# Column order of the pooling layer's projection weights: the group-order tuple and the prefetch of the first weight block

A Trainium2 kernel in Tile, reviewed for correctness before it was run.

## The reference

~~~python
import math
import jax, jax.numpy as jnp
from jax import lax
import numpy as np
D_MODEL = 1024
BATCH = 1
SEQ = 1024
DEPTH = 2
N_HEADS = 16
N_KV_HEADS = 4
HEAD_DIM = 64
GROUP = N_HEADS // N_KV_HEADS
ATTN_WIDTH = N_HEADS * HEAD_DIM
KV_WIDTH = N_KV_HEADS * HEAD_DIM
WINDOW = 128
BLOCK = 128
ATTN_IN = 2 * ATTN_WIDTH + 2 * KV_WIDTH
POOL_WIDTH = D_MODEL
POOL_WINDOWS = (2, 4, 8, 16)
N_POOL_GROUPS = len(POOL_WINDOWS)
POOL_GC = POOL_WIDTH // N_POOL_GROUPS
POOL_IN = 2 * POOL_WIDTH
N_MIXERS = 2
N_A = (DEPTH + 1) // 2
N_B = DEPTH // 2
EPS = 1e-6
def rmsnorm(x, g):
    xf = x.astype(jnp.float32)
    y = xf * lax.rsqrt(jnp.mean(xf * xf, axis=-1, keepdims=True) + EPS)
    return (y * g.astype(jnp.float32)).astype(x.dtype)
def swa_with_sinks(q, k, v, sinks):
    B, S = q.shape[0], q.shape[1]
    nb = S // BLOCK
    qb = q.reshape(B, nb, BLOCK, N_KV_HEADS, GROUP, HEAD_DIM)
    def band(t):
        tb = t.reshape(B, nb, BLOCK, N_KV_HEADS, HEAD_DIM)
        prev = jnp.pad(tb, ((0, 0), (1, 0), (0, 0), (0, 0), (0, 0)))[:, :-1]
        return jnp.concatenate([prev, tb], axis=2)
    kc, vc = band(k), band(v)
    s = jnp.einsum('bnqhgd,bnkhd->bnhgqk', qb, kc).astype(jnp.float32)
    s = s * (1.0 / math.sqrt(HEAD_DIM))
    qi = jnp.arange(BLOCK)[:, None]
    kj = jnp.arange(2 * BLOCK)[None, :]
    diff = qi + BLOCK - kj
    in_band = (diff >= 0) & (diff < WINDOW)
    not_pad = (jnp.arange(nb)[:, None, None] > 0) | (kj[None] >= BLOCK)
    valid = in_band[None] & not_pad
    s = jnp.where(valid[None, :, None, None], s, -jnp.inf)
    sink = sinks.astype(jnp.float32).reshape(N_KV_HEADS, GROUP)[:, :, None, None]
    m = jnp.maximum(jnp.max(s, axis=-1, keepdims=True), sink)
    p = jnp.exp(s - m)
    denom = jnp.sum(p, axis=-1, keepdims=True) + jnp.exp(sink - m)
    p = (p / denom).astype(v.dtype)
    o = jnp.einsum('bnhgqk,bnkhd->bnqhgd', p, vc)
    return o.reshape(B, S, ATTN_WIDTH)
def attn_layer(h, w_in, sinks, w_out):
    B, S, _ = h.shape
    proj = h @ w_in
    q, k, v, z = jnp.split(proj, [ATTN_WIDTH, ATTN_WIDTH + KV_WIDTH, ATTN_WIDTH + 2 * KV_WIDTH], axis=-1)
    q = q.reshape(B, S, N_KV_HEADS, GROUP, HEAD_DIM)
    k = k.reshape(B, S, N_KV_HEADS, HEAD_DIM)
    v = v.reshape(B, S, N_KV_HEADS, HEAD_DIM)
    o = swa_with_sinks(q, k, v, sinks)
    return (o * jax.nn.silu(z)) @ w_out
def multiscale_pool(u):
    B, S, _ = u.shape
    uf = u.astype(jnp.float32).reshape(B, S, N_POOL_GROUPS, POOL_GC)
    cs = jnp.pad(jnp.cumsum(uf, axis=1), ((0, 0), (1, 0), (0, 0), (0, 0)))
    outs = []
    for gi, w in enumerate(POOL_WINDOWS):
        c = cs[:, :, gi]
        lower = jnp.pad(c[:, :S + 1 - w], ((0, 0), (w - 1, 0), (0, 0)))
        count = jnp.minimum(jnp.arange(1, S + 1), w).astype(jnp.float32)[None, :, None]
        outs.append((c[:, 1:] - lower) / count - uf[:, :, gi])
    return jnp.stack(outs, axis=2).astype(u.dtype)
def pool_layer(h, w_in, w_mix, scale, w_out):
    B, S, _ = h.shape
    u, z = jnp.split(h @ w_in, [POOL_WIDTH], axis=-1)
    p = multiscale_pool(u)
    m = jnp.einsum('bsgc,gcd->bsgd', p, w_mix).reshape(B, S, POOL_WIDTH) * scale
    return (m * jax.nn.silu(z)) @ w_out
def first_inputs(seed: int = 0) -> dict:
    key = jax.random.key(seed)
    ks = jax.random.split(key, 12)
    out_scale = 1.0 / math.sqrt(2.0 * DEPTH)
    x = jax.random.normal(ks[0], (BATCH, SEQ, D_MODEL), jnp.float32)
    norm_g = 1.0 + 0.05 * jax.random.normal(ks[1], (DEPTH, D_MODEL), jnp.float32)
    attn_w_in = jax.random.normal(ks[2], (N_A, D_MODEL, ATTN_IN), jnp.float32) * D_MODEL ** -0.5
    attn_sinks = 0.5 * jax.random.normal(ks[3], (N_A, N_HEADS), jnp.float32)
    attn_w_out = jax.random.normal(ks[4], (N_A, ATTN_WIDTH, D_MODEL), jnp.float32) * ATTN_WIDTH ** -0.5 * out_scale
    pool_w_in = jax.random.normal(ks[5], (N_B, D_MODEL, POOL_IN), jnp.float32) * D_MODEL ** -0.5
    pool_w_mix = jax.random.normal(ks[6], (N_B, N_POOL_GROUPS, POOL_GC, POOL_GC), jnp.float32) * POOL_GC ** -0.5
    pool_scale = 1.0 + 0.1 * jax.random.normal(ks[7], (N_B, POOL_WIDTH), jnp.float32)
    pool_w_out = jax.random.normal(ks[8], (N_B, POOL_WIDTH, D_MODEL), jnp.float32) * POOL_WIDTH ** -0.5 * out_scale
    final_g = 1.0 + 0.05 * jax.random.normal(ks[9], (D_MODEL,), jnp.float32)
    return {"x": x, "norm_g": norm_g, "attn_w_in": attn_w_in, "attn_sinks": attn_sinks,
            "attn_w_out": attn_w_out, "pool_w_in": pool_w_in, "pool_w_mix": pool_w_mix,
            "pool_scale": pool_scale, "pool_w_out": pool_w_out, "final_g": final_g}
def first_block(x, norm_g, attn_w_in, attn_sinks, attn_w_out, pool_w_in, pool_w_mix,
              pool_scale, pool_w_out, final_g):
    for i in range(DEPTH):
        h = rmsnorm(x, norm_g[i])
        j = i // N_MIXERS
        if i % N_MIXERS == 0:
            y = attn_layer(h, attn_w_in[j], attn_sinks[j], attn_w_out[j])
        else:
            y = pool_layer(h, pool_w_in[j], pool_w_mix[j], pool_scale[j], pool_w_out[j])
        x = x + y.astype(x.dtype)
    return rmsnorm(x, final_g)
DEPTH_2 = 1
GRID_W = 64
N_META = 16
NA_HEADS = 8
NA_HEAD_DIM = 64
NA_WIDTH = NA_HEADS * NA_HEAD_DIM
NA_WIN_H = 8
NA_WIN_W = 16
HG_HEADS = 4
HG_DK = 128
HG_DV = 128
HG_KDIM = HG_HEADS * HG_DK
HG_VDIM = HG_HEADS * HG_DV
HG_CHUNK = 16
D_FF = 4 * D_MODEL
IN_SPLIT = (NA_WIDTH, NA_WIDTH, NA_WIDTH,
            HG_KDIM, HG_KDIM, HG_KDIM, HG_VDIM, HG_VDIM,
            D_MODEL, D_MODEL)
IN_COLS = sum(IN_SPLIT)
def rms_norm(x, g):
    xf = x.astype(jnp.float32)
    y = xf * lax.rsqrt(jnp.mean(xf * xf, axis=-1, keepdims=True) + EPS)
    return (y * g.astype(jnp.float32)).astype(x.dtype)
def split_cols(a):
    outs, off = [], 0
    for n in IN_SPLIT:
        outs.append(a[..., off:off + n])
        off += n
    return outs
def neighbourhood_attention(q, k, v, rpb):
    B, L, H, dh = q.shape
    T = L - N_META
    rows = T // GRID_W
    kh = min(NA_WIN_H, rows)
    scale = dh ** -0.5
    qm, km, vm = q[:, :N_META], k[:, :N_META], v[:, :N_META]
    qg = q[:, N_META:].reshape(B, rows, GRID_W, H, dh)
    kg = k[:, N_META:].reshape(B, rows, GRID_W, H, dh)
    vg = v[:, N_META:].reshape(B, rows, GRID_W, H, dh)
    r = jnp.arange(rows)
    row_start = jnp.clip(r - kh // 2, 0, rows - kh)
    row_idx = row_start[:, None] + jnp.arange(kh)[None, :]
    k_blk = kg[:, row_idx]
    v_blk = vg[:, row_idx]
    s_win = jnp.einsum('brchd,brjwhd->bhrcjw', qg, k_blk).astype(jnp.float32) * scale
    c = jnp.arange(GRID_W)
    col_start = jnp.clip(c - NA_WIN_W // 2, 0, GRID_W - NA_WIN_W)
    in_win = (c[None, :] >= col_start[:, None]) & (c[None, :] < col_start[:, None] + NA_WIN_W)
    dr = row_idx - r[:, None]
    dc = jnp.clip(c[None, :] - c[:, None], -(NA_WIN_W - 1), NA_WIN_W - 1)
    bias = rpb.astype(jnp.float32)[:, dr[:, None, :, None] + NA_WIN_H - 1,
                                   dc[None, :, None, :] + NA_WIN_W - 1]
    s_win = jnp.where(in_win[:, None, :], s_win + bias[None], -1e30)
    s_meta = jnp.einsum('brchd,bmhd->bhrcm', qg, km).astype(jnp.float32) * scale
    s = jnp.concatenate([s_win.reshape(B, H, rows, GRID_W, kh * GRID_W), s_meta], axis=-1)
    p = jax.nn.softmax(s, axis=-1).astype(v.dtype)
    p_win = p[..., :kh * GRID_W].reshape(B, H, rows, GRID_W, kh, GRID_W)
    p_meta = p[..., kh * GRID_W:]
    o_grid = (jnp.einsum('bhrcjw,brjwhd->brchd', p_win, v_blk)
              + jnp.einsum('bhrcm,bmhd->brchd', p_meta, vm)).reshape(B, T, H, dh)
    s_mm = jnp.einsum('bmhd,bnhd->bhmn', qm, km).astype(jnp.float32) * scale
    p_mm = jax.nn.softmax(s_mm, axis=-1).astype(v.dtype)
    o_meta = jnp.einsum('bhmn,bnhd->bmhd', p_mm, vm)
    return jnp.concatenate([o_meta, o_grid], axis=1)
def chunk_scan(q, k, v, log_f):
    B, L, H, dk = q.shape
    dv = v.shape[-1]
    n = L // HG_CHUNK
    def to_chunks(a):
        return a.reshape(B, n, HG_CHUNK, H, a.shape[-1]).transpose(1, 0, 3, 2, 4)
    tri = jnp.tril(jnp.ones((HG_CHUNK, HG_CHUNK), dtype=bool))
    def step(S, inp):
        qi, ki, vi, gi = inp
        b = jnp.cumsum(gi, axis=-2)
        o_inter = jnp.einsum('bhtk,bhkv->bhtv', qi * jnp.exp(b), S)
        diff = jnp.where(tri[:, :, None], b[..., :, None, :] - b[..., None, :, :], -jnp.inf)
        A = jnp.einsum('bhtk,bhsk,bhtsk->bhts', qi, ki, jnp.exp(diff))
        o_intra = jnp.einsum('bhts,bhsv->bhtv', A, vi)
        b_last = b[..., -1:, :]
        S_new = (jnp.exp(b_last[..., 0, :])[..., None] * S
                 + jnp.einsum('bhsk,bhsv->bhkv', ki * jnp.exp(b_last - b), vi))
        return S_new, o_inter + o_intra
    S0 = jnp.zeros((B, H, dk, dv), jnp.float32)
    _, o = lax.scan(step, S0, (to_chunks(q), to_chunks(k), to_chunks(v), to_chunks(log_f)))
    return o.transpose(1, 0, 3, 2, 4).reshape(B, L, H, dv)
def hgrn2_branch(q, z_fwd, z_bwd, i, g, lb, gain):
    B, L, _ = q.shape
    dtype = q.dtype
    def heads(a, d):
        return a.astype(jnp.float32).reshape(B, L, HG_HEADS, d)
    qh = jax.nn.silu(heads(q, HG_DK))
    vh = heads(i, HG_DV)
    def gates(z, lb_dir):
        lb_h = lb_dir.reshape(HG_HEADS, HG_DK)
        log_f = jnp.logaddexp(jnp.log(lb_h), jnp.log1p(-lb_h) + jax.nn.log_sigmoid(heads(z, HG_DK)))
        return -jnp.expm1(log_f), log_f
    k_f, lf_f = gates(z_fwd, lb[0])
    k_b, lf_b = gates(z_bwd, lb[1])
    rev = lambda a: jnp.flip(a, axis=1)
    o = chunk_scan(qh, k_f, vh, lf_f) + rev(chunk_scan(rev(qh), rev(k_b), rev(vh), rev(lf_b)))
    o = o * lax.rsqrt(jnp.mean(o * o, axis=-1, keepdims=True) + EPS)
    o = o.reshape(B, L, HG_VDIM) * gain.astype(jnp.float32) * jax.nn.silu(g.astype(jnp.float32))
    return o.astype(dtype)
def second_inputs(seed: int = 0) -> dict:
    key = jax.random.key(seed)
    ks = jax.random.split(key, 14)
    f32 = jnp.float32
    nrm = lambda k, shape, s: jax.random.normal(k, shape, f32) * s
    return {
        "x": nrm(ks[0], (BATCH, SEQ, D_MODEL), 1.0),
        "meta_tokens": nrm(ks[1], (N_META, D_MODEL), 1.0),
        "w_in": nrm(ks[2], (DEPTH_2, D_MODEL, IN_COLS), D_MODEL ** -0.5),
        "w_na_out": nrm(ks[3], (DEPTH_2, NA_WIDTH, D_MODEL), NA_WIDTH ** -0.5),
        "w_hg_out": nrm(ks[4], (DEPTH_2, HG_VDIM, D_MODEL), HG_VDIM ** -0.5),
        "w_o": nrm(ks[5], (DEPTH_2, D_MODEL, D_MODEL), D_MODEL ** -0.5),
        "w_up": nrm(ks[6], (DEPTH_2, D_MODEL, D_FF), D_MODEL ** -0.5),
        "w_down": nrm(ks[7], (DEPTH_2, D_FF, D_MODEL), D_FF ** -0.5),
        "norm_mix": 1.0 + nrm(ks[8], (DEPTH_2, D_MODEL), 0.05),
        "norm_mlp": 1.0 + nrm(ks[9], (DEPTH_2, D_MODEL), 0.05),
        "norm_final": 1.0 + nrm(ks[10], (D_MODEL,), 0.05),
        "hg_norm": 1.0 + nrm(ks[11], (DEPTH_2, HG_VDIM), 0.05),
        "na_rpb": nrm(ks[12], (DEPTH_2, NA_HEADS, 2 * NA_WIN_H - 1, 2 * NA_WIN_W - 1), 0.1),
        "hg_lb_logits": nrm(ks[13], (2, DEPTH_2 + 1, HG_KDIM), 0.5),
    }
def second_block(x, meta_tokens, w_in, w_na_out, w_hg_out, w_o, w_up, w_down,
              norm_mix, norm_mlp, norm_final, hg_norm, na_rpb, hg_lb_logits):
    B = x.shape[0]
    h = jnp.concatenate([jnp.broadcast_to(meta_tokens.astype(x.dtype)[None], (B, N_META, D_MODEL)), x], axis=1)
    L = h.shape[1]
    lb_all = jnp.cumsum(jax.nn.softmax(hg_lb_logits.astype(jnp.float32), axis=1), axis=1)
    for l in range(DEPTH_2):
        a = rms_norm(h, norm_mix[l])
        (q_na, k_na, v_na, q_hg, z_f, z_b, i_hg, g_hg, gate_na, gate_hg) = split_cols(a @ w_in[l])
        hd = lambda t: t.reshape(B, L, NA_HEADS, NA_HEAD_DIM)
        y_na = neighbourhood_attention(hd(q_na), hd(k_na), hd(v_na), na_rpb[l]).reshape(B, L, NA_WIDTH) @ w_na_out[l]
        y_hg = hgrn2_branch(q_hg, z_f, z_b, i_hg, g_hg, lb_all[:, l], hg_norm[l]) @ w_hg_out[l]
        mix = jax.nn.sigmoid(gate_na) * y_na + jax.nn.sigmoid(gate_hg) * y_hg
        h = h + mix @ w_o[l]
        m = rms_norm(h, norm_mlp[l])
        h = h + jnp.square(jax.nn.relu(m @ w_up[l])) @ w_down[l]
    h = rms_norm(h, norm_final)
    return h[:, N_META:]
def setup_inputs(seed=0):
    out = dict(first_inputs(seed))
    for name, value in second_inputs(seed + 1).items():
        if name != "x":
            out[name + "_2"] = value
    return out
def reference(
    x, norm_g, attn_w_in, attn_sinks, attn_w_out, pool_w_in, pool_w_mix, pool_scale, pool_w_out,
    final_g, meta_tokens_2, w_in_2, w_na_out_2, w_hg_out_2, w_o_2, w_up_2, w_down_2, norm_mix_2,
    norm_mlp_2, norm_final_2, hg_norm_2, na_rpb_2, hg_lb_logits_2,
):
    x = first_block(
        x, norm_g, attn_w_in, attn_sinks, attn_w_out, pool_w_in, pool_w_mix, pool_scale,
        pool_w_out, final_g,
    )
    return second_block(
        x, meta_tokens_2, w_in_2, w_na_out_2, w_hg_out_2, w_o_2, w_up_2, w_down_2, norm_mix_2,
        norm_mlp_2, norm_final_2, hg_norm_2, na_rpb_2, hg_lb_logits_2,
    )
_drawn_inputs = setup_inputs
def setup_inputs(seed=0):
    import zlib
    import numpy as np
    out = dict(_drawn_inputs(seed))
    spreads = {}
    factors = {'attn_sinks': 8.0, 'hg_norm_2': 3.246, 'na_rpb_2': 8.0, 'hg_lb_logits_2': 3.477}
    for name, (base, spread) in spreads.items():
        noise = np.random.default_rng([zlib.crc32(name.encode()), seed]).standard_normal(out[name].shape)
        drawn = base * np.exp(spread * noise) if base else spread * noise
        out[name] = __import__('jax').numpy.asarray(drawn.astype(out[name].dtype))
    for name, factor in factors.items():
        out[name] = (out[name] * factor).astype(out[name].dtype)
    return out
~~~

## The kernel before

This version gave wrong values:

~~~text
output 0 (1, 1024, 1024): relative error 2.053e-01 (under 2e-2 is asked for); farthest at (0, 469, 200): 0.03195241466164589 for 1.332279920578003
~~~

Parts that the change does not touch are left out, as marked.

~~~python
import itertools
from contextlib import ExitStack
import concourse.bass as bass
import concourse.tile as tile
from concourse import mybir
from concourse.masks import make_identity
from concourse._compat import with_exitstack
F32 = mybir.dt.float32
F32R = mybir.dt.float32r
BF16 = mybir.dt.bfloat16
U8 = mybir.dt.uint8
I32 = mybir.dt.int32
AF = mybir.ActivationFunctionType
ALU = mybir.AluOpType
AX = mybir.AxisListType
PSUM = bass.MemoryType.PSUM
P = 128
T = 1024
D = 1024
NT = T // P
KT = D // P
NM = 16
TM = T + NM
EPS = 1e-6
NEG = -1e30
def fused_kernel(tc, a, out, stop=None, dbg=None):
# ... lines 27 to 33 left out
    const = ctx.enter_context(tc.tile_pool(name="const", bufs=1))
    small = ctx.enter_context(tc.tile_pool(name="small", bufs=6))
    wpool = ctx.enter_context(tc.tile_pool(name="wpool", bufs=3))
    xt = ctx.enter_context(tc.tile_pool(name="xt", bufs=1))
    ident = const.tile([P, P], F32, name="ident")
    make_identity(nc, ident)
    warm = const.tile([P, 1], F32, name="warm")
    nc.vector.memset(warm, 0.0)
    nc.scalar.activation(out=warm, in_=warm, func=AF.Exp)
    def load_w(*parts):
        raw = wpool.tile([P, 1024], F32, name="wraw", bufs=3)
# ... lines 45 to 47 left out
    def split_w(view, shape, cut=1):
# ... lines 49 to 51 left out
        hi = wpool.tile([P, 1024], F32R, name="whi")
        lo = wpool.tile([P, 1024], F32R, name="wlo")
# ... lines 54 to 65 left out
    def cols(w, c0):
        return (lambda r: r.rearrange("p (k c) -> p k c", k=KT), w[:, c0:c0 + P].rearrange("(k p) c -> p k c", p=P))
    def w_cols(w, c0):
        raw = load_w(cols(w, c0))
        return split_w(raw.rearrange("p (k c) -> p k c", k=KT), [KT, P])
# ... lines 71 to 105 left out
    def small3(c):
        return [small.tile([P, c], F32, name=f"{v}{c}", bufs=6 if c in (1, 4) else 1) for v in ("hx", "r", "w")]
# ... lines 108 to 113 left out
    def rnorm(src, n, pool, tag="junk", rows=P, **kw):
        junk = pool.tile([P, 1024], BF16, name=tag, **kw)
        ss = small.tile([P, 1], F32, name="ss")
        nc.scalar.activation(out=junk[:rows, :src.shape[-1]], in_=src, func=AF.Square, accum_out=ss[:rows])
        return rsqrt(ss, n, rows)
    class XT:
# ... lines 120 to 122 left out
        def at(self, k, sl):
            i = int(sl.start >= self.cut)
            assert i or sl.stop <= self.cut
            if i not in self.h:
                self.h[i] = xt.tile([P, KT, 512 if i else 528], F32R, name=f"xh{i}")
                self.l[i] = xt.tile([P, KT, 512 if i else 528], F32R, name=f"xl{i}")
# ... lines 129 to 144 left out
    def pieces_fm(ps_pool, xx, w, evac, cs=slice(0, T), cut=1):
        got, kn = [], KT // cut
        def one(sl, i):
# ... lines 148 to 150 left out
            if i == 0:
                got[1:] = [ps_pool.tile([P, 512], F32, name="mm")]
# ... lines 153 to 165 left out
    def bank():
        return psm.tile([P, 512], F32, name="mm")
# ... lines 168 to 174 left out
    def load_w11(w, c=0, qs=(0, 2)):
        return load_d([wpool.tile([P, 1024], F32, name="wraw", bufs=3).rearrange("p (k c) -> p k c", k=2)
# ... lines 177 to 184 left out
    def split_b(b_):
        res = []
        for i in range(2):
            hi, lo = [wpool.tile([P, 1024], F32R, name=n).rearrange("p (k c) -> p k c", k=2) for n in ("whi", "wlo")]
# ... lines 189 to 200 left out
    def split_a(tag, parts):
        return split_into(xt.tile([P, KT, 512], F32R, name=tag), parts)
    def split_group(view, n):
        hv, lv = [wpool.tile([P, 1024], F32R, name=m)[:, :n * P].rearrange("p (k c) -> p k c", k=n)
# ... lines 205 to 243 left out
    def project_pairs(w, col, npr, xx, sh, gcol, rows, a11, a12, stage, raw_tile, opened, res, w0, scaled, NF):
# ... lines 245 to 257 left out
        def raw():
            return wpool.tile([P, 1024], F32, name="wraw", bufs=3).rearrange("p (k c) -> p k c", k=KT)
# ... lines 260 to 271 left out
        def split_first(p):
            r_ = load_w(cols(w, col(p, 0))).rearrange("p (k c) -> p k c", k=KT)
            hv, lv = [wpool.tile([P, 1024], F32R, name=m).rearrange("p (k c) -> p k c", k=KT) for m in ("whi", "wlo")]
# ... lines 275 to 331 left out
            c22 = res.copy(p, "22", c_)
            g = split_group(r2, KT)
            n2 = load_raw(p + 2, 1)
            product(b_, "S3", [v[:, LO] for v in g], False)
            res.add(p, "22", c22, b_)
            if p + 1 >= NF:
                ready[p + 1] = added[0].ins
            product(c_, "S4", [v[:, HI] for v in g], False)
            res.add(p, "12", c12, c_)
            g = split_group(r1[:, HI], 4)
            n1 = load_raw(p + 2, 0)
            product(b_, "A22", g, False)
            res.last(p, b_)
            return n1, n2
        rs = {0: r0, 1: [load_raw(1, i) for i in range(2)]}
        for p in range(npr):
            res.start(p)
            rs[p + 2] = pair(p, *rs.pop(p))
    x = a["x"][0]
    lay = ExitStack()
    otp = lay.enter_context(tc.tile_pool(name="otp", bufs=1))
    ot = otp.tile([P, KT, T], F32, name="ot")
    for t in range(NT):
        nc.sync.dma_start(out=ot[:, t, :], in_=x[t * P:(t + 1) * P, :])
        if t == 3:
            wk0 = load_w(cols(a["attn_w_in"][0], 1024))
            wk1 = load_w(cols(a["attn_w_in"][0], 1024 + P))
    vecs = const.tile([P, 56], F32, name="vecs")
    g_attn, g_pool, c_scale = vecs[:, 0:8], vecs[:, 8:16], vecs[:, 16:24]
    g_mix, g_mlp = vecs[:, 24:32], vecs[:, 32:40]
    rfin = const.tile([P, NT], F32, name="rfin")
    lb = const.tile([P, 2, 2, 4], F32, name="lb")
    lm = const.tile([P, 2, 4], F32, name="lm")
    w_in, w_out = a["attn_w_in"][0], a["attn_w_out"][0]
    w_pin, w_mix, w_pout = a["pool_w_in"][0], a["pool_w_mix"][0], a["pool_w_out"][0]
    dram = ctx.enter_context(tc.tile_pool(name="dram", bufs=1, space=bass.MemoryType.DRAM))
    d_x1 = dram.tile([NT, P, D], F32, name="d_x1")
    d_m = {n: dram.tile([P, 4, 512], F32, name=f"d_m{n}") for n in ("A11", "A12", "A22", "S1", "S2", "S3", "S4")}
    def split_ot(cs, hfs, eng):
        for c in cs:
            for hf in hfs:
                sl = slice(hf * 512, hf * 512 + 512)
                split_evac(*oo.at(c, sl), ot[:, c, sl], eng)
    def out_weights(kp, ch):
        parts = []
        for k in range(2):
            c = kp * 2 + k
            for j in range(2):
                r0 = (8 * (c // 4) + 4 * j + c % 4) * 64
                parts.append((lambda r, j=j, k=k: r[64 * j:64 * j + 64, k * 512:(k + 1) * 512],
                              w_out[r0:r0 + 64, ch * 512:ch * 512 + 512]))
        raw = load_w(*parts)
        h, l = split_w(raw.rearrange("p (k c) -> p k c", k=2), [2, 512])
        return [(h[:, k, :], l[:, k, :]) for k in range(2)]
    def out_piece(ps_pool, kp, ws, dst, t):
        ps = ps_pool.tile([P, 512], F32, name="mm")
        tsl = slice(t * P, (t + 1) * P)
        mm3(ps, [(oo.at(kp * 2 + k, tsl), ws[k]) for k in range(2)])
        nc.vector.tensor_tensor(out=dst, in0=dst, in1=ps, op=ALU.add)
    with lay:
        with ExitStack() as ph:
            kv = ph.enter_context(tc.tile_pool(name="kv", bufs=1))
            qp = ph.enter_context(tc.tile_pool(name="qp", bufs=2))
            sp = ph.enter_context(tc.tile_pool(name="sp", bufs=3))
            SB = 3
            psm = ph.enter_context(tc.tile_pool(name="psm", bufs=6 - SB, space=PSUM))
            psa = ph.enter_context(tc.tile_pool(name="psa", bufs=2, space=PSUM))
            rows = f(qp.tile([P, T], F32R, name="q4", bufs=4)[:64, :P])
            sink = kv.tile([P, 16], F32, name="sink")
            nc.scalar.dma_start(out=rows[:8, :], in_=a["norm_g"][0].rearrange("(k p) -> k p", p=P))
            r0 = 8
# ... lines 403 to 407 left out
            def columns(r0, r1):
                vp = psa.tile([P, 512], F32, name="PT")
                nc.tensor.transpose(vp[:, :r1 - r0], rows[r0:r1, :], ident[r0:r1, r0:r1])
                nc.vector.tensor_copy(out=vecs[:, r0:r1], in_=vp[:, :r1 - r0])
            mask = kv.tile([P, 256], F32, name="mask")
# ... lines 413 to 425 left out
            def project_q(c):
                qh = qp.tile([P, T], F32R, name="q4", bufs=4)
                ql = qp.tile([P, T], F32R, name="q4", bufs=4)
# ... lines 429 to 431 left out
            kh = kv.tile([P, 2, T], F32R, name="kh")
            kl = kv.tile([P, 2, T], F32R, name="kl")
            def squares(t0, n):
                ssq = small.tile([P, n], F32, name="nm" if n == 2 else "ss4")
                for i in range(n):
                    junk = sp.tile([P, 1024], BF16, name="s")
# ... lines 438 to 445 left out
            def operand(t0, xn):
                transposed(lambda k: psa.tile([P, 512], F32, name="S", bufs=SB) if k % (SB + 2) < SB else
                           psa.tile([P, 512], F32, name="PT"), xn, g_attn, xx, t0)
# ... lines 449 to 477 left out
            nsink = kv.tile([P, 16], F32, name="nsink")
            nc.vector.tensor_scalar_mul(nsink, sink, -1.0)
            vh = kv.tile([P, NT, 256], F32R, name="vh")
            vl = kv.tile([P, NT, 256], F32R, name="vl")
            wv = w_rows(w_in, 0, KT, 1280, 256)
            for t in range(NT):
                ps = psm.tile([P, 512], F32, name="mm")
# ... lines 485 to 493 left out
            def scores(c, b):
# ... lines 495 to 500 left out
                sps = [psa.tile([P, 512], F32, name="S", bufs=SB)[:, :256] for _ in range(2)]
                s = sp.tile([P, 2, 257], F32, name="s")
                nm = small.tile([P, 2], F32, name="nm")
                rs = small.tile([P, 2], F32, name="rs")
# ... lines 505 to 522 left out
            def transposes(b, s):
                pps = psa.tile([P, 512], F32, name="PT").rearrange("p (k h q) -> p k h q", k=2, h=2)
# ... lines 525 to 528 left out
                ph_ = sp.tile([P, 2, 2, P], F32R, name="ph", bufs=2)
                pl_ = sp.tile([P, 2, 2, P], F32R, name="pl", bufs=2)
                split_evac(ph_[:, kk], pl_[:, kk], pps[:, kk])
                return ph_, pl_
            def values(c, b, pt):
                p2 = c // 4
                qsl = slice(b * P, (b + 1) * P)
                ops = psm.tile([P, 512], F32, name="mm")
# ... lines 537 to 544 left out
            x0 = otp.tile([P, 4, 512], F32, name="x0")
# ... lines 546 to 577 left out
        ur = xp.enter_context(tc.tile_pool(name="ur", bufs=1, side="right"))
        psm = xp.enter_context(tc.tile_pool(name="psm", bufs=8, space=PSUM))
        def u_tile(dt=F32):
            return ur.tile([P, 16 + T], dt, name="u", bufs=3)
        def s_tile(dt=F32):
            return ur.tile([P, 16 + T], dt, name="sum", bufs=3)
        def z_tile():
            return ur.tile([P, T], F32, name="z", bufs=2)
        def raw_tile():
            return ur.tile([P, KT, P], F32, name="raw", bufs=4)
        ea = ur.tile([P, 3, 512], F32, name="ea")
        X = Rows([z_tile() for _ in range(2)] + [u_tile()[:, :T] for _ in range(2)]
                 + [raw_tile().rearrange("p k c -> p (k c)") for _ in range(4)],
                 [ur.tile([P, 8], F32, name=f"nss{h}") for h in range(2)], lambda: ea[:, 0, :])
        fa = [s_tile() for _ in range(2)]
        def a11(j):
            return fa[j // 2][:, j % 2 * 512:j % 2 * 512 + 512]
        for t in range(NT):
            if t < 4:
                nc.gpsimd.tensor_copy(out=X.at(t, 0), in_=x0[:, t, :])
                nc.scalar.dma_start(out=X.at(t, 1), in_=x[t * P:(t + 1) * P, 512:])
            else:
                nc.scalar.dma_start(out=X.x[t], in_=x[t * P:(t + 1) * P, :])
        split_ot(range(4), (1,), nc.gpsimd)
        split_ot(range(4, KT), (0,), nc.vector)
        split_ot(range(4, KT), (1,), nc.vector)
        for kp in range(2):
            for ch in range(2):
                ws = out_weights(kp, ch) if ch else ws0[kp]
                for t in range(0 if ch else 4, NT):
                    out_piece(psm, kp, ws, X.at(t, ch), t)
        xx = XT()
        for h in range(2):
            for ch in range(2):
                ws = out_weights(2, ch)
                for t in range(4 * h, 4 * h + 4):
                    out_piece(psm, 2, ws, X.at(t, ch), t)
            ws = [out_weights(3, ch) for ch in range(2)]
            if h:
                with tc.issue_after(scaled[0]):
                    wu0 = w_cols(w_pin, 0)
            for i in range(4):
                t = 4 * h + i
                for ch in range(2):
                    out_piece(psm, 3, ws[ch], X.at(t, ch), t)
                    X.squares(t, ch)
                nc.sync.dma_start(out=d_x1[t], in_=X.x[t])
                if t == 3:
                    scaled = X.norms(0, 4)
                if t == 6:
                    X.norms(4, 3)
                for k in ((0, 1, 2), (3, 4, 5), (6, 7), ())[i] if h else ():
                    turn_half(xx, X.x, g_pool, k, a11)
        scaled = X.norms(7, 1)
    if stop == "attn":
        ctx.close()
        return
    w2 = a["w_in_2"][0]
    d_h = dram.tile([NT, P, D], F32, name="d_h")
    d_na = dram.tile([4, P, T], F32, name="d_na")
    d_hg = dram.tile([4, P, T], F32, name="d_hg")
    d_y = dram.tile([8, P, T], F32, name="d_y")
    d_gate = dram.tile([16, P, T], F32, name="d_gate")
    d_rpb = dram.tile([8 * 15 + 8, 16, 127], F32, name="d_rpb")
    TOK = slice(NM, NM + T)
    MTOK = [slice(0, 264), slice(264, 528), slice(528, TM)]
    def gate(ps_pool, pool, g, cut=1, bufs=2, w=None):
        def ev(ps, sl):
            st = pool() if callable(pool) else pool.tile([P, 512], F32, name="gate", bufs=bufs)
            nc.scalar.activation(out=st, in_=ps, func=AF.Tanh if g < 8 else AF.Sigmoid, scale=0.5 if g < 8 else 1.0)
            nc.sync.dma_start(out=d_gate[g][:, sl.start - NM:sl.stop - NM], in_=st)
        return pieces_fm(ps_pool, x2, lambda: w or w_cols(w2, 4096 + g * P), ev, TOK, cut)
    with ExitStack() as ph:
        pn_ = ExitStack()
        pn = pn_.enter_context(tc.tile_pool(name="pn", bufs=1))
        sh = {i: [pn.tile([P, 4, 512], F32R, name=f"s{i}{n}") for n in "hl"] for i in (2, 3, 4)}
        cnt = pn.tile([P, 4, 16], F32, name="cnt")
# ... lines 655 to 658 left out
        rp = pn.tile([P, 127], F32, name="rp")
# ... lines 660 to 673 left out
        class Pooled:
# ... lines 675 to 690 left out
            def opened(self, p):
                if p and p % 2 == 0:
                    mix(GO[p // 2 - 1], p // 2 - 1)
                self.steps()
                if p == 5:
# ... lines 696 to 708 left out
            def last(self, p, ps):
                c_ = self.dst(p, "21")
                if p % 2:
                    ended[:] = [nc.scalar.activation(out=c_, in_=ps, func=AF.Silu).ins, added[0].ins]
                else:
                    nc.scalar.copy(out=c_, in_=ps)
                if p in EARLY:
                    c_ = self.dst(p, "11")
                    nc.scalar.activation(out=c_, in_=ea[:, p - 2, :], func=AF.Silu if p % 2 else AF.Copy)
                if p % 2:
                    self.steps(len(self.todo))
                else:
                    self.pp[p // 2] = {}
                    for j in (1, 0):
                        self.todo += self.pooled(p // 2, j)
                    n = len(self.todo) // 2
                    self.todo.insert(n + 1, self.todo.pop(n - 1))
            def pooled(self, g, j):
                q, g = g, GO[g]
                u, win, cur = self.t.pop((2 * q, j)), 2 << g, []
                cur.append(u)
                def doubled(step):
                    nxt, lo = s_tile(), 2 * step - 1
                    vec(nxt[:, lo:], cur[-1][:, lo:], cur[-1][:, lo - step:16 + T - step], ALU.add)
                    cur.append(nxt)
                def less_u():
                    pr, c_ = u[:, 16:], cur[-1]
                    first = small.tile([P, 16], F32, name="first", bufs=2)
                    vec(first, c_[:, 16:32], cnt[:, g, :], ALU.mult)
                    vec(pr[:, :16], first, u[:, 16:32], ALU.subtract)
                    nc.vector.scalar_tensor_tensor(out=pr[:, 16:], in0=c_[:, 32:], scalar=1.0 / win, in1=u[:, 32:],
                                                   op0=ALU.mult, op1=ALU.subtract)
                def cut():
                    self.pp[q][j] = s_tile(F32R)[:, :T], u_tile(F32R)[:, :T]
                    split_evac(*self.pp[q][j], u[:, 16:])
                return [lambda k=k: doubled(1 << k) for k in range(g + 1)] + [less_u, cut]
        GO, ended = (2, 3, 0, 1), []
        pooled = Pooled()
        GM = {"A11": (0, 0), "A12": (1, 0), "A22": (1, 1)}
        def mix(g, q):
            wm, pp = w_rows(w_mix[g], 0, 2, 0, 256), pooled.pp.pop(q)
            zs = [pooled.t.pop((2 * q + 1, j)) for j in range(2)]
            m = {(j, h): zs[j][:, h * 512:h * 512 + 512] for j in range(2) for h in range(2)}
            for j, h in ((0, 0), (1, 0), (0, 1), (1, 1)):
                ps = bank()
                mm3(ps, [((wm[k][0][:, j * P:(j + 1) * P], wm[k][1][:, j * P:(j + 1) * P]),
                          [t_[:, h * 512:h * 512 + 512] for t_ in pp[k]]) for k in range(2)])
                nc.vector.scalar_tensor_tensor(out=m[j, h], in0=ps, scalar=c_scale[:, 2 * g + j:2 * g + j + 1],
                                               in1=m[j, h], op0=ALU.mult, op1=ALU.mult)
                if q == 3 and not h:
                    split_evac(oa[j][:, 3, :], oa[j][:, 7, :], m[j, h])
                if q < 3 or (j, h) == (1, 1):
                    for n, v in GM.items():
                        if v == (j, h):
                            nc.sync.dma_start(out=d_m[n][:, q, :], in_=m[j, h])
            s2 = s_tile()[:, :512]
            for n, c_, x_, y_, op in (("S3", m[0, 0], m[0, 1], m[0, 0], ALU.subtract),
                                      ("S1", m[0, 1], m[0, 1], m[1, 1], ALU.add), ("S2", s2, m[1, 1], m[0, 0], ALU.add),
                                      ("S4", m[1, 0], m[1, 0], s2, ALU.subtract)):
                vec(c_, x_, y_, op)
                nc.sync.dma_start(out=d_m[n][:, q, :], in_=c_)
        wv = w_pout.rearrange("(q j p) c -> p q j c", j=2, p=P)
        project_pairs(w_pin, lambda p, i: (p % 2) * 1024 + (2 * GO[p // 2] + i) * P, 8, xx, sh, g_pool, X.x, a11,
                      lambda j: (stage(), False), stage, raw_tile, opened, pooled, wu0, scaled[0], 5)
        pn_.close()
        mp = ph.enter_context(tc.tile_pool(name="mp", bufs=1, reuse_waits="tile"))
        w21, w22, w12 = [in_two(mp.tile([P, 4, 512], F32, name=n)) for n in ("w21", "w22", "w12")]
        QS = (GO[0], GO[2])
        w11 = load_w11(wv, 0, QS)
        oa = [xt.tile([P, KT, 512], F32R, name=n) for n in ("xh0", "xl0")]
        ra = {}
        for j, n in enumerate(("A11", "A12")):
# ... lines 781 to 785 left out
        load_d(w12, wv, 0, 1, 0, QS)
        with tc.issue_after(ended[0]):
            for (j, q), r_ in ra.items():
                nq = r_.shape[1]
                h_, l_ = oa[j][:, q:q + nq, :], oa[j][:, 4 + q:4 + q + nq, :]
                nc.scalar.copy(out=h_, in_=r_)
                with tc.issue_after(ended[1]):
                    vec(l_, r_, f(h_), ALU.subtract)
            ops = split_b(w11)
        X = Rows([raw_tile().rearrange("p k c -> p (k c)") for _ in range(4)], None, None)
# ... lines 796 to 798 left out
        load_x(0, 0)
        mix(GO[3], 3)
        X.x += [z_tile() for _ in range(2)] + [u_tile()[:, :T] for _ in range(2)]
        junk = ea[:, 0, :]
        ss = [[mp.tile([P, 8], F32, name=f"nss{h}{i}") for i in range(2)] for h in range(2)]
        fg, mt = [s_tile()[:, :D] for _ in range(2)]
        ring = {}
        def load_m(n):
            ring[n] = mp.tile([P, 4, 512], F32, name="ub", bufs=3)
# ... lines 808 to 844 left out
        def meta_into_xt():
# ... lines 846 to 849 left out
            mg = mp.tile([P, KT, NM], F32, name="mg")
            vec(mg, mv, g_mix.unsqueeze(2).broadcast_to([P, KT, NM]), ALU.mult)
            split_evac(*x2.at(slice(0, KT), slice(0, NM)), mg)
        B, A_ = banks4(), banks4()
# ... lines 854 to 872 left out
        C = banks4()
        times(C, *ops, True)
        ops = split_a("xl0", in_two(ring["S4"])), split_b(w22)
        with tc.issue_after(made[0].ins):
            mj = ea[:, 1:, :].rearrange("p a b -> p (a b)")
            sm_ = small.tile([P, 1], F32, name="ss")
# ... lines 879 to 884 left out
        t4 = list(zip(*[in_two(mp.tile([P, 4, 512], F32R, name=n, bufs=b)) for n, b in (("ub", 3), ("w22", 1))]))
# ... lines 886 to 891 left out
        for n, ks in enumerate(((), (), (), (0, 1, 2), (3, 4), (5, 6), (7,), ())):
# ... lines 893 to 902 left out
            if n in (1, 4):
                wg.append(w_cols(w2, 4096 + len(wg) * P))
            if n == 6:
                second_norms(4, 3)
        gt, gts = mp.tile([P, 4, 512], F32, name="w21"), itertools.count()
# ... lines 908 to 919 left out
        with tc.issue_after(scaled[0]):
            wk0_ = w_cols(w2, 512)
        last = scaled
    xp.close()
    xx = x2
    with ExitStack() as ph:
        kp = ph.enter_context(tc.tile_pool(name="kp", bufs=1))
        pc = ph.enter_context(tc.tile_pool(name="pc", bufs=1))
        sp = ph.enter_context(tc.tile_pool(name="sp", bufs=4))
        bp = ph.enter_context(tc.tile_pool(name="bp", bufs=2))
        qp = ph.enter_context(tc.tile_pool(name="qp", bufs=2))
        psm = ph.enter_context(tc.tile_pool(name="psm", bufs=2, space=PSUM))
        pst = ph.enter_context(tc.tile_pool(name="pst", bufs=2, space=PSUM))
        pss = ph.enter_context(tc.tile_pool(name="pss", bufs=4, space=PSUM))
        rm = pc.tile([P, 2, 12], F32, name="rm")
# ... lines 935 to 942 left out
        ci = pc.tile([P, 32], I32, name="ci")
        cp = pc.tile([P, 32], I32, name="cp")
# ... lines 945 to 950 left out
        cm = pc.tile([P, 3, 32], F32, name="cm")
        ct = pc.tile([P, 32], F32, name="ct")
# ... lines 953 to 959 left out
        def bias_rows(h):
            be = bp.tile([P, 16, 48], F32, name="be")
# ... lines 962 to 966 left out
        def bias_half(be, hq):
            bm = bp.tile([P, 12, 48], F32, name="bm")
# ... lines 969 to 971 left out
        def bias(bm, ty):
            bi = bp.tile([P, 4, 100], F32, name="bi", bufs=6)
# ... lines 974 to 981 left out
        def project_q(c):
            def ev(ps, sl):
                hq = int(sl.start > NM)
                qh = qp.tile([P, 512], F32R, name="qh", bufs=3)
                ql = qp.tile([P, 512], F32R, name="ql", bufs=3)
                qs[c, hq] = (qh, ql)
                v = [t_.rearrange("p (a r c) -> p a r c", r=8, c=16) for t_ in (qh, ql)]
                split_evac(v[0], v[1], ps.rearrange("p (r a c) -> p a r c", a=4, c=16))
            return pieces_fm(psm, xx, lambda: w_cols(w2, c * P), ev, TOK, 2)
        def project_kv(c, n):
            def ev(ps, sl):
                if (c, n) not in kraw:
                    kraw[c, n] = kp.tile([P, TM], F32, name=f"raw{n}")
                nc.scalar.copy(out=kraw[c, n][:, sl], in_=ps)
            return pieces_fm(psm, xx, lambda: w_cols(w2, 512 * (n + 1) + c * P) if c + n else wk0_, ev, MTOK, 2)
        def by_blocks(raw, hq, copy):
            copy(lambda t_: t_[:, :, :96].rearrange("p b (r c) -> p b r c", c=8),
# ... lines 999 to 1001 left out
        def keys(c, hq):
            kx = [qp.tile([P, 8, 100], F32R, name=f"k{n}") for n in "hl"]
            by_blocks(kraw[c, 0], hq, lambda v, src: split_evac(v(kx[0]), v(kx[1]), src))
            return [t_.rearrange("p b n -> p (b n)") for t_ in kx]
        def values_of(c, hq):
            vt = qp.tile([P, 8, 100], F32, name="vt", bufs=1)
            by_blocks(kraw[c, 1], hq, lambda v, src: nc.scalar.copy(out=v(vt), in_=src))
            def turn():
                vx = [qp.tile([P, 8, P], F32R, name=f"v{n}") for n in "hl"]
                for b0 in range(0, 8, 4):
                    tp = pst.tile([P, 512], F32, name="PT")
# ... lines 1013 to 1018 left out
        def na_scores(u, a_, bs):
            (qh, ql), (kh, kl) = u["q"], u["k"]
            ksl, qsl = slice(K0[a_] * 100, K0[a_] * 100 + 400), slice(a_ * P, (a_ + 1) * P)
            sps = [pss.tile([P, 512], F32, name="S")[:, :400] for _ in range(2)]
# ... lines 1023 to 1028 left out
            for j in range(2):
                s = sp.tile([P, 400], F32, name="s")
                mx = small.tile([P, 1], F32, name="mx")
                rs = small.tile([P, 1], F32, name="rs1")
# ... lines 1033 to 1039 left out
        def na_transposes(u, a_, ss):
            vh, vl = u["v"]
            terms = []
            for k0 in range(0, 4, 2):
                pps = pst.tile([P, 512], F32, name="PT").rearrange("p (k h q) -> p k h q", k=2, h=2)
# ... lines 1045 to 1047 left out
                p_h = sp.tile([P, 2, 2, P], F32R, name="ph")
                p_l = sp.tile([P, 2, 2, P], F32R, name="pl")
# ... lines 1050 to 1054 left out
        def na_values(u, a_, terms):
            ops = psm.tile([P, 512], F32, name="mm")
# ... lines 1057 to 1084 left out
        for i in range(34):
            if i < 32:
                (c, hq), a_ = halves[i // 4], i % 4
                u = us[c, hq]
                if a_ == 0:
                    u["q"], u["o"] = qs.pop((c, hq)), qp.tile([P, 512], F32, name="ona")
# ... lines 1091 to 1113 left out
    if stop == "na":
        with tc.tile_pool(name="dbg", bufs=1) as dp:
            tt = dp.tile([P, 4, T], F32, name="tt")
# ... lines 1117 to 1120 left out
    with ExitStack() as ph:
        pc = ph.enter_context(tc.tile_pool(name="pc", bufs=1))
        gp = ph.enter_context(tc.tile_pool(name="gp", bufs=2))
        psm = ph.enter_context(tc.tile_pool(name="psm", bufs=2, space=PSUM))
        psa = ph.enter_context(tc.tile_pool(name="psa", bufs=4, space=PSUM))
        pst = ph.enter_context(tc.tile_pool(name="pst", bufs=2, space=PSUM))
        H, GB = 512, 4
        gn = pc.tile([P, 4], F32, name="gn")
        nc.gpsimd.dma_start(out=gn, in_=a["hg_norm_2"][0].rearrange("(h p) -> p h", p=P))
        xr_ = pc.tile([P, P], I32, name="xr_")
        xs_ = pc.tile([P, P], I32, name="xs_")
# ... lines 1132 to 1134 left out
        lvl = pc.tile([P, 7, P], U8, name="lvl")
# ... lines 1136 to 1138 left out
        vv = pc.tile([P, NT, H], F32, name="vv")
        vm = pc.tile([P, H], F32, name="vm")
        for vg in range(2):
            cs = slice(vg * 256, vg * 256 + 256)
            wv = w_rows(w2, 0, KT, 3072 + vg * 256, 256)
            for t in range(-1, NT):
                ps = psm.tile([P, 512], F32, name="mm")
# ... lines 1146 to 1173 left out
        class Head:
            def __init__(self, hh):
                self.hh, self.t = hh, {}
            def tile(self, name, hf, shape=None, bufs=2):
                if (name, hf) not in self.t:
                    self.t[name, hf] = gp.tile(shape or [P, 2, H], F32, name=name, bufs=bufs)
                return self.t[name, hf]
            def fk(self, hf):
                return self.tile("F", hf), self.tile("K", hf, bufs=4)
            def projections(self):
                hh = self.hh
                def fwd(ps, sl):
                    if sl.start == 0:
                        forget(ps[:, :NM], self.tile("Fm", 0, [P, NM]), self.tile("Km", 0, [P, NM]), 0, hh)
                        ps, sl = ps[:, NM:], slice(NM, sl.stop)
                    hf, v = token_part(sl)
                    F, K = self.fk(hf)
                    forget(ps, F[:, 0, v], K[:, 0, v], 0, hh)
                def bwd(ps, sl):
                    hf, v = token_part(sl)
                    F, K = self.fk(hf)
                    forget(ps, F[:, 1, v], K[:, 1, v], 1, hh)
                return (pieces_fm(psm, xx, lambda: w_cols(w2, 2048 + hh * P), fwd, MTOK, 2)
                        + pieces_fm(psm, xx, lambda: w_cols(w2, 2560 + hh * P), bwd, TOK, 2)
                        + pieces_fm(psm, xx, lambda: w_cols(w2, 1536 + hh * P), lambda ps, sl: silu(
                            self.tile("QS", token_part(sl)[0], [P, H]), ps), TOK, 2))
            def out_gate(self):
                def ev(ps, sl):
                    silu(self.tile("gs", 0, [P, T], 1)[:, sl.start - NM:sl.stop - NM], ps)
                return pieces_fm(psm, xx, lambda: w_cols(w2, 3584 + self.hh * P), ev, TOK, 2)
            def meta_state(self):
                n, ft, Km = 1, self.t["Fm", 0], self.t["Km", 0]
                while n < NM:
# ... lines 1207 to 1210 left out
                    if nb > 1:
                        nf = gp.tile([P, nb], F32, name=f"fm{nb}")
# ... lines 1213 to 1215 left out
                tp = pst.tile([P, 512], F32, name="tp")
                nc.tensor.transpose(tp[:NM, :P], Km, ident)
                kmt = gp.tile([P, P], F32, name="kmt", bufs=1)
                nc.scalar.copy(out=kmt[:NM], in_=tp[:NM, :P])
                s0 = pst.tile([P, 512], F32, name="tp")
                nc.tensor.matmul(s0[:, :P], lhsT=kmt[:NM], rhs=vm[:NM, self.hh * P:(self.hh + 1) * P], start=True,
                                 stop=True)
                self.Sf = gp.tile([P, NT, P], F32, name="Sf", bufs=1)
                self.Sb = gp.tile([P, NT, P], F32, name="Sb", bufs=1)
                nc.scalar.copy(out=self.Sf[:, 0, :], in_=s0[:, :P])
            def begin(self, hf):
                (F, K), QS = self.fk(hf), self.t["QS", hf]
                Q, A = self.tile("Q", hf), self.tile("A", hf, [P, 4, P])
                nc.vector.tensor_tensor(out=Q[:, 0, :], in0=QS, in1=F[:, 1, :], op=ALU.mult)
                nc.vector.tensor_tensor(out=Q[:, 1, :], in0=QS, in1=F[:, 0, :], op=ALU.mult)
                kd = gp.tile([P, H], F32, name="kc", bufs=2)
                nc.gpsimd.tensor_tensor(out=kd, in0=K[:, 0, :], in1=K[:, 1, :], op=ALU.add)
                aps = psa.tile([P, 512], F32, name="A").rearrange("p (c t) -> p c t", c=4)
# ... lines 1234 to 1238 left out
            def level(self, l, hf):
# ... lines 1240 to 1242 left out
                kc = gp.tile([P, H], F32, name="kc", bufs=2)
                nc.scalar.copy(out=kc.rearrange("p (b h n) -> p b h n", h=2, n=n), in_=pat(K, 0, n, nb))
                aps = psa.tile([P, 512], F32, name="A").rearrange("p (c t) -> p c t", c=4)
# ... lines 1246 to 1252 left out
                nxt = self.t["tot", hf] = gp.tile([P, 2, nb], F32, name=f"t{l}")
                tv = tcur.rearrange("p d (b h) -> p d b h", h=2)
                nc.vector.tensor_tensor(out=nxt, in0=tv[:, :, :, 0], in1=tv[:, :, :, 1], op=ALU.mult)
            def states(self, d, hf):
                K, tcur, Sf, Sb = self.t["K", hf], self.t["tot", hf], self.Sf, self.Sb
                tp = pst.tile([P, 512], F32, name="tp")
                for ch in range(4):
                    nc.tensor.transpose(tp[:, ch * P:(ch + 1) * P], K[:, d, ch * P:(ch + 1) * P], ident)
                kt_ = gp.tile([P, H], F32, name="kt")
                nc.scalar.copy(out=kt_, in_=tp)
                kvp = pst.tile([P, 512], F32, name="tp")
# ... lines 1264 to 1278 left out
            def output(self, hf):
                Q, A, hh = self.t["Q", hf], self.t["A", hf], self.hh
                hc = slice(hh * P, (hh + 1) * P)
                ops = psa.tile([P, 512], F32, name="A")
# ... lines 1283 to 1290 left out
                ss = small.tile([P, 4], F32, name="ss4")
                sq = gp.tile([P, P], BF16, name="sq", bufs=1)
# ... lines 1293 to 1296 left out
                y = gp.tile([P, H], F32, name="kt")
# ... lines 1298 to 1301 left out
            def finish(self, hf):
                hh, y = self.hh, self.t["y", hf]
                tp = pst.tile([P, 512], F32, name="tp")
# ... lines 1305 to 1307 left out
                oh_ = gp.tile([P, H], F32, name="oh")
# ... lines 1309 to 1335 left out
        def y_na(d_, hf):
# ... lines 1337 to 1339 left out
            st = gp.tile([P, 512], F32, name="gate", bufs=GB)
            nc.sync.dma_start(out=st, in_=d_gate[d_][:, sl])
            ps = psm.tile([P, 512], F32, name="mm")
# ... lines 1343 to 1375 left out
    if stop == "hg":
        with tc.tile_pool(name="dbg", bufs=1) as dp:
            tt = dp.tile([P, 4, T], F32, name="tt")
# ... lines 1379 to 1383 left out
    NPR = w_up.shape[1] // (2 * P)
    d_x = dram.tile([NT, P, D], F32, name="d_x")
    d_u = {n: dram.tile([P, NPR, 512], F32, name=f"d_{n}") for n in ("A11", "A12", "A22", "S1", "S2", "S3", "S4")}
    x0p = ctx.enter_context(tc.tile_pool(name="x0p", bufs=1))
    st = ctx.enter_context(tc.tile_pool(name="st", bufs=1, side="right", reuse_waits="tile"))
    x1_ = ExitStack()
    ctx.callback(x1_.close)
    x1p = x1_.enter_context(tc.tile_pool(name="x1p", bufs=1, side="right"))
    fa = x0p.tile([P, 8, 512], F32, name="fa")
    xa_ = ExitStack()
    ctx.callback(xa_.close)
    xa = xa_.enter_context(tc.tile_pool(name="xap", bufs=1)).tile([P, 4, D], F32, name="Xa")
    xb = x1p.tile([P, 4, D], F32, name="Xb")
    psm = ctx.enter_context(tc.tile_pool(name="psm", bufs=8, space=PSUM))
    xx = XT()
    stb = st.tile([P, 10, 512], F32, name="st")
# ... lines 1400 to 1405 left out
    X = Rows([x_[:, i, :] for x_ in (xa, xb) for i in range(4)],
             [st.tile([P, 8], F32, name=f"nss{h}") for h in range(2)],
             lambda: st.tile([P, 1024], BF16, name="junk", bufs=1))
    with ExitStack() as ph:
        mp = ph.enter_context(tc.tile_pool(name="mp", bufs=1))
        a21, a22, w12, w22 = [mp.tile([P, 4, 512], F32, name=n) for n in ("a21", "a22", "w12", "w22")]
# ... lines 1412 to 1466 left out
        B, A_ = banks4(), banks4()
# ... lines 1468 to 1486 left out
        C = banks4()
# ... lines 1488 to 1492 left out
        t4 = list(zip(*[in_two(mp.tile([P, 4, 512], F32R, name=n)) for n in ("a22", "w22")]))
        for i in range(2):
            split_evac(*t4[i], w21[i])
        wu0 = load_w(cols(w_up, 0))
        add_x(C, 0, 1, False, True)
        scaled = X.norms(0, 4)
        with tc.issue_after(scaled[0]):
            wu0 = split_w(wu0.rearrange("p (k c) -> p k c", k=KT), [KT, P])
        for n, ks in enumerate(((), (), (0, 1, 2), (3, 4), (5, 6), (7,), (), ())):
            t = [n % 4]
# ... lines 1503 to 1522 left out
    NCH = NPR // 4
# ... lines 1524 to 1529 left out
    def load_w2(c):
        wx = xt.tile([P, KT, 512], F32, name="xh1")
# ... lines 1532 to 1537 left out
    with ExitStack() as ph:
        xs = ph.enter_context(tc.tile_pool(name="xs", bufs=1, reuse_waits="tile"))
        sh = {i: [xs.tile([P, 4, 512], F32R, name=f"s{i}{n}") for n in "hl"] for i in (2, 3, 4)}
        def raw_tile():
            return wp2.tile([P, KT, P], F32, name="raw")
        def opened():
            nonlocal wp2
            x1_.close()
            wp2 = ph.enter_context(tc.tile_pool(name="wp2", bufs=4, side="right", reuse_waits="tile"))
# ... lines 1547 to 1586 left out
        project_pairs(w_up, lambda p, i: (2 * p + i) * P, NPR, xx, sh, g_mlp, X.x, lambda j: fa[:, j, :],
                      lambda j: (fa[:, 4 + j, :], True), stage, raw_tile, opened, Squares(), wu0, scaled[0], 4)
    with ExitStack() as ph:
        bb = ph.enter_context(tc.tile_pool(name="bb", bufs=4, reuse_waits="tile"))
        X = ph.enter_context(tc.tile_pool(name="xpool3", bufs=1, reuse_waits="tile")).tile([P, NT, D], F32, name="X3")
        ba = ph.enter_context(tc.tile_pool(name="ba", bufs=1, side="right", reuse_waits="tile"))
        blocks.append(ba.tile([P, 4, 512], F32, name="ub"))
        nf = ba.tile([P, D], F32, name="nf")
        fin = {}
        def half_done(t, ch):
            g = t if t >= 4 else 0
            if g not in fin:
                fin[g] = st.tile([P, 8], F32, name="fin", bufs=5)
            csl = slice(ch * 512, ch * 512 + 512)
            i = 4 * ch + (t if t < 4 else 0)
            junk = st.tile([P, 1024], BF16, name="junk", bufs=1)
# ... lines 1603 to 1620 left out
        def load_w21(c):
            return load_d([bb.tile([P, 2, 512], F32, name="wb") for _ in range(2)], wd, 1, 0, c)
# ... lines 1623 to 1625 left out
        def split_n(n):
            t_ = split_into(xt.tile([P, KT, 512], F32R, name=("xh0", "xl0", "xl1")[n % 3]),
# ... lines 1628 to 1649 left out
        for c in range(NCH):
            n, last = 7 * c, c == NCH - 1
            B, A_ = banks4(), banks4()
# ... lines 1653 to 1665 left out
            C = banks4()
# ... lines 1667 to 1691 left out
_INS = ["x", "norm_g", "attn_w_in", "attn_sinks", "attn_w_out", "pool_w_in", "pool_w_mix", "pool_scale",
        "pool_w_out", "final_g", "meta_tokens_2", "w_in_2", "w_na_out_2", "w_hg_out_2", "w_o_2", "w_up_2",
        "w_down_2", "norm_mix_2", "norm_mlp_2", "norm_final_2", "hg_norm_2", "na_rpb_2", "hg_lb_logits_2"]
def kernel(**inputs):
# ... lines 1696 to 1701 left out
    for name in _INS:
        v = _np.ascontiguousarray(inputs[name])
        arrays[f"in_{name}_dram"] = v
        args[name] = nc.dram_tensor(f"in_{name}_dram", v.shape, mybir.dt.from_np(v.dtype), kind="ExternalInput").ap()
    out = nc.dram_tensor("out_0_dram", (1, T, D), F32, kind="ExternalOutput").ap()
# ... lines 1707 to 1711 left out
~~~

## The change

The pooling layer handles its four window groups in the order given by `GO`, not in storage order. This change moves `GO` up to the top-level constants so that code before the pooling phase can use it. The early prefetch of the first pair's weights then takes its column offset from `GO[0]`. The weights made ready ahead of `project_pairs` are thus the ones its `col` function names for pair 0.

~~~diff
--- before.py
+++ after.py
@@ -363,8 +363,9 @@
     lb = const.tile([P, 2, 2, 4], F32, name="lb")
     lm = const.tile([P, 2, 4], F32, name="lm")
     w_in, w_out = a["attn_w_in"][0], a["attn_w_out"][0]
     w_pin, w_mix, w_pout = a["pool_w_in"][0], a["pool_w_mix"][0], a["pool_w_out"][0]
+    GO = (2, 3, 0, 1)
     dram = ctx.enter_context(tc.tile_pool(name="dram", bufs=1, space=bass.MemoryType.DRAM))
     d_x1 = dram.tile([NT, P, D], F32, name="d_x1")
     d_m = {n: dram.tile([P, 4, 512], F32, name=f"d_m{n}") for n in ("A11", "A12", "A22", "S1", "S2", "S3", "S4")}
     def split_ot(cs, hfs, eng):
@@ -614,9 +615,9 @@
                     out_piece(psm, 2, ws, X.at(t, ch), t)
             ws = [out_weights(3, ch) for ch in range(2)]
             if h:
                 with tc.issue_after(scaled[0]):
-                    wu0 = w_cols(w_pin, 0)
+                    wu0 = w_cols(w_pin, GO[0] * 2 * P)
             for i in range(4):
                 t = 4 * h + i
                 for ch in range(2):
                     out_piece(psm, 3, ws[ch], X.at(t, ch), t)
@@ -741,9 +742,9 @@
                 def cut():
                     self.pp[q][j] = s_tile(F32R)[:, :T], u_tile(F32R)[:, :T]
                     split_evac(*self.pp[q][j], u[:, 16:])
                 return [lambda k=k: doubled(1 << k) for k in range(g + 1)] + [less_u, cut]
-        GO, ended = (2, 3, 0, 1), []
+        ended = []
         pooled = Pooled()
         GM = {"A11": (0, 0), "A12": (1, 0), "A22": (1, 1)}
         def mix(g, q):
             wm, pp = w_rows(w_mix[g], 0, 2, 0, 256), pooled.pp.pop(q)
~~~

## The check

The check is the build for the chip, then a run in the instruction-level simulator with its race detector on. The run must end, and the outputs must be finite and agree with the reference within bounds. The ways it can end:

A. it passes
B. a data race: two accesses to the same memory (SBUF, PSUM or DRAM) that nothing orders, a PSUM bank conflict among them
C. a semaphore race: a wait that different increments can meet, or an increment or clear that is not ordered with a wait and can change what the wait sees
D. deadlock or hang: instructions wait on each other for ever, whether the build finds the cycle, the simulator stops, or the run times out
E. NaN or inf turns up in an output or on the way
F. wrong values: finite, but they differ from the reference by more than the check allows
G. a read of memory that was never written or still holds another tile's data, or an access out of bounds
H. the build refuses the kernel: no space, an operand or instruction that the hardware rules do not allow, or a check of the builder such as low-precision accumulation
I. the chip stops the program with an error

## The review, before the run

The prefetch is the riskiest place. `project_pairs` receives `lambda p, i: (p % 2) * 1024 + (2 * GO[p // 2] + i) * P` as its column function and `wu0` as `w0`, the split weights for p = 0, i = 0. With GO = (2, 3, 0, 1), `col(0, 0)` is (0) * 1024 + (4 + 0) * 128 = 512. The new line gives `GO[0] * 2 * P` = 2 * 2 * 128 = 512. The old line gave 0, which is group 0's first block. The raw blocks that `load_raw(p, i)` brings in presumably use `col`, so pair 0 mixed two column blocks.

**Does that explain the old error?** In a seven-product scheme, wrong weights in the two products fed from `w0` spoil all four quadrants of pair 0.
- The added variance of u in group 2 is about (2 + 1 + 1 + 1) / 4 = 1.25.
- Multiply by 7/8 for the pool filter, 0.355 for silu squared, 1/4 for the output scale squared and 1/4 for one group in four. The result is about 0.024, or 0.156 rms, on a stream of about 1.04 rms. That is 0.15 relative.
- The gated branches and the squared relu of the second block amplify this to roughly 0.2. The report says 0.205.
- A second ordering fault as large as one output-weight block left in storage order would add about 0.03 of variance and push the final error to about 0.3. The number fits a single fault, though the estimate is rough.

**Other users of the order:**
- `pooled` does `q, g = g, GO[g]`, pops `(2 * q, j)` by position and takes `win = 2 << g` and `cnt[:, g, :]` by group. Its doublings run over `range(g + 1)`. Consistent.
- `mix(GO[p // 2 - 1], p // 2 - 1)` and `mix(GO[3], 3)` take `w_mix[g]` and `c_scale[:, 2 * g + j...]` by group. They take `pooled.t` and `d_m[n][:, q, :]` by position. Consistent.
- `QS = (GO[0], GO[2])` = (2, 0). Runs of two groups give 2, 3, 0, 1, the order of the positions in `d_m`. `load_w11(wv, 0, QS)` and `load_d(w12, wv, 0, 1, 0, QS)` pass it. The loads of `w21` and `w22` are not in view.
- For q = 3 the direct `split_evac(oa[j][:, 3, :], oa[j][:, 7, :], ...)` matches the `q` and `4 + q` layout used for `ra`.
- S3 = A21 − A11, S1 = A21 + A22, S2 = A22 + S3, S4 = A12 − S2. The in-place order of the `vec` calls is right.
- The `w_up` prefetch uses column 0, and its `col` is `(2 * p + i) * P`, which is 0 at p = 0. Safe.

**Scope and names.** `GO` is assigned before the h loop that now reads it. The `Pooled` methods `opened` and `pooled` and the `col` lambda see it as a closure. `ended = []` still precedes `ended[:] = [...]`. No visible line rebinds `GO`.

**Bounds and shapes.** `w_cols` slices columns 512 to 640 of 2048. The shape and stride match the old slice.

**Ordering, slots, semaphores, PSUM.** The instruction list, tiles, tags, engines and `issue_after(scaled[0])` are unchanged; only one DRAM read offset moves. `w_pin` is an input and nothing visible writes it. The previous version built and ran to a finite comparison, so slot pressure, banks and waits carry over. No new uninitialised read appears, because the same `wraw`, `whi` and `wlo` tiles are filled.

**Numerics.** The hi/lo F32R splits are untouched. Values return to the intended scale, so no new source of NaN appears.

The place that deserves the least trust is the hidden `w21` and `w22` loads and `load_d`'s use of `qs`. The size of the old error argues that they are right.

A 92%, B 1%, C 0.5%, D 0.5%, E 0.5%, F 4.5%, G 0.5%, H 0.3%, I 0.2%.

Forecast: A.

## The result

The version passed the check. It also gave the right result on a Trainium2 chip.

## Why

**The column offset.** `project_pairs` is given `lambda p, i: (p % 2) * 1024 + (2 * GO[p // 2] + i) * P` as its column function, and `wu0` as the weights already split. With `GO = (2, 3, 0, 1)`, pair 0 and block 0 give (2 * 2 + 0) * 128 = 512. The line `wu0 = w_cols(w_pin, GO[0] * 2 * P)` also gives 2 * 2 * 128 = 512, so the prefetched block is the one that the column function names.

The earlier try decides this. With `wu0 = w_cols(w_pin, 0)` the run ended in wrong values, a relative error of 2.053e-01. The only difference that reaches the machine is the start column of one read from `w_pin`. Moving `GO` up and leaving `ended = []` behind change where Python names are bound, and the tuple keeps its value.

**The rest of the order.** The version passed, so, as far as a comparison within 2e-2 can show, every other place that depends on the group order agrees with the column function at this tuple. In the printed code, `pooled` takes its tiles by position with `self.t.pop((2 * q, j))`. It takes the window by group with `win = 2 << g` and the counts with `cnt[:, g, :]`. `mix(g, q)` reads `w_mix[g]` and `c_scale[:, 2 * g + j:2 * g + j + 1]` by group, and writes `d_m[n][:, q, :]` by position. The output weights receive the order through `QS = (GO[0], GO[2])`. The loads of `w21` and `w22` are among the lines left out, and the passing run covers them.

**Ordering, slots and banks.** Nothing here changed. The same tiles, engines and `with tc.issue_after(scaled[0]):` stand around the load. Columns 512 to 640 lie inside the 2048 columns of `w_pin`, with the same shape and stride as columns 0 to 128. The version before also ran to a finite comparison, so the fault was one of values and not of scheduling.

**Small slips that would break it** (all not run):
- `GO[0] * P` would fetch column 256, the first block of group 1. Nothing in the build could object, since the slice is legal.
- Leaving the assignment of `GO` only at its old place would make the new line read a local name before it is bound. Python would stop while tracing the kernel.
- Reordering `GO` so that it starts with another group, while the prefetch keeps a literal offset, repeats the old fault. A literal 0 agrees only with an order that starts with group 0.

**What the evidence does not settle.** How the wrong block spread through pair 0 is not visible, because most of `project_pairs` and all of `load_raw` are left out. No run measures the first block alone, so the share of the 0.205 that arises in group 2 and the share added by the second block are unknown. The passing run gives no error figure, so the margin below 2e-2 is unknown too.

## On a chip

The Trainium skill's PSUM page says that the written-bits persist from one kernel to the next within a runtime process and that the chip does not guard the accumulation rules. The change touches no matmul flag, and the run on a Trainium2 chip gave the right result, so nothing shown points to a fault of that kind here.

## The review in hindsight

The forecast was right. The deciding step was evaluating the column function at pair 0: "With GO = (2, 3, 0, 1), `col(0, 0)` is (0) * 1024 + (4 + 0) * 128 = 512", set against the new offset of 512 and the old one of 0. That names the earlier fault and its repair from two printed lines.

The argument from the size of the old error is weaker than its figures suggest. The 1.25 for the added variance rests on how the prefetched block enters the products, in lines left out, and the step from 0.15 to "roughly 0.2" has no calculation behind it. The review called the estimate rough, but then relied on it to clear the hidden `w21` and `w22` loads. Those loads proved right, which shows the conclusion and not the estimate. The sounder support was the printed code: `QS` follows `GO`, and `mix` separates group from position throughout.

## What to carry to other kernels

When the processing order of groups is a permutation, evaluate each consumer's index at the first trip and compare the numbers, including prefetches issued long before the loop. A literal offset 0 in a prefetch is correct only while the order begins with group 0. Such a mismatch stays in bounds and keeps shapes and schedule the same, so the build accepts it; here the comparison with the reference was the check that showed it.
